# Norm statistics on the Pool engine, earlier roots and scales in the FFN tail, and a regrouped opening of the mixers' output projection

A Trainium2 kernel in Tile, reviewed for correctness before it was run.

## The reference

~~~python
import jax, jax.numpy as jnp
from jax import lax
import numpy as np
D_MODEL = 1024
BATCH = 1
SEQ = 512
DEPTH = 2
D_MIX = D_MODEL
N_MIXERS = 4
D_GROUP = D_MIX // N_MIXERS
HEAD_DIM = 64
N_HEADS = D_GROUP // HEAD_DIM
CONF_KERNEL = 31
SHORT_KERNEL = 3
POOL_WINDOWS = (2, 4, 8, 16)
POOL_GROUP = D_GROUP // len(POOL_WINDOWS)
CHUNK = 128
D_FF = 2816
N_IN_PIECES = 8
D_IN = N_IN_PIECES * D_GROUP
FFN_RESIDUAL = 0.5
EPS = 1e-6
kernel_name = "hybrid_macaron_parallel_conv_pool_gmlp"
def rmsnorm(x, g):
    xf = x.astype(jnp.float32)
    y = xf * lax.rsqrt(jnp.mean(xf * xf, axis=-1, keepdims=True) + EPS)
    return (y * g.astype(jnp.float32)).astype(x.dtype)
def layernorm(x, g, b):
    xf = x.astype(jnp.float32)
    mu = jnp.mean(xf, axis=-1, keepdims=True)
    xc = xf - mu
    y = xc * lax.rsqrt(jnp.mean(xc * xc, axis=-1, keepdims=True) + EPS)
    return (y * g.astype(jnp.float32) + b.astype(jnp.float32)).astype(x.dtype)
def causal_depthwise_conv(x, w):
    k, c = w.shape
    return lax.conv_general_dilated(
        x, w[:, None, :].astype(x.dtype), window_strides=(1,), padding=[(k - 1, 0)],
        dimension_numbers=("NWC", "WIO", "NWC"), feature_group_count=c)
def swiglu(h, w1, w3, w2):
    return (jax.nn.silu(h @ w1) * (h @ w3)) @ w2
def conformer_conv(val, gate, conv_w, conv_b, ln_g, ln_b):
    y = val * jax.nn.sigmoid(gate)
    y = causal_depthwise_conv(y, conv_w) + conv_b
    return jax.nn.silu(layernorm(y, ln_g, ln_b))
def short_gated_conv(b_gate, c_gate, xv, conv_w):
    return b_gate * causal_depthwise_conv(c_gate * xv, conv_w)
def multiscale_pool(xp, pool_w, pool_scale):
    bsz, s, _ = xp.shape
    xf = xp.astype(jnp.float32)
    cs = jnp.cumsum(xf, axis=1)
    pos = jnp.arange(1, s + 1, dtype=jnp.float32)[:, None]
    outs = []
    for g, w in enumerate(POOL_WINDOWS):
        sl = slice(g * POOL_GROUP, (g + 1) * POOL_GROUP)
        c = cs[..., sl]
        lagged = jnp.pad(c, ((0, 0), (w, 0), (0, 0)))[:, :s]
        mean = (c - lagged) / jnp.minimum(pos, float(w))
        outs.append(mean - xf[..., sl])
    d = jnp.stack(outs, axis=2).astype(xp.dtype)
    y = jnp.einsum("bsgc,gcd->bsgd", d, pool_w).reshape(bsz, s, D_GROUP)
    return y * pool_scale
def chunked_spatial_gating(u, v, ln_g, ln_b, w_s, b_s):
    bsz, s, _ = v.shape
    v = layernorm(v, ln_g, ln_b)
    vc = v.reshape(bsz, s // CHUNK, CHUNK, N_HEADS, HEAD_DIM)
    mask = jnp.tril(jnp.ones((CHUNK, CHUNK), dtype=bool))
    ws = jnp.where(mask[None], w_s, 0.0).astype(v.dtype)
    mixed = jnp.einsum("hts,bnshc->bnthc", ws, vc) + b_s.T[None, None, :, :, None]
    return u * mixed.reshape(bsz, s, D_GROUP)
def setup_inputs(seed: int = 0) -> dict:
    key = jax.random.key(seed)
    ks = iter(jax.random.split(key, 32))
    def nrm(shape, scale):
        return jax.random.normal(next(ks), shape, dtype=jnp.float32) * scale
    def gain(shape):
        return 1.0 + nrm(shape, 0.02)
    L = DEPTH
    return {
        "x": nrm((BATCH, SEQ, D_MODEL), 1.0),
        "ffn1_norm": gain((L, D_MODEL)),
        "ffn1_w1": nrm((L, D_MODEL, D_FF), D_MODEL ** -0.5),
        "ffn1_w3": nrm((L, D_MODEL, D_FF), D_MODEL ** -0.5),
        "ffn1_w2": nrm((L, D_FF, D_MODEL), D_FF ** -0.5),
        "mix_norm": gain((L, D_MODEL)),
        "w_in": nrm((L, D_MODEL, D_IN), D_MODEL ** -0.5),
        "conf_conv_w": nrm((L, CONF_KERNEL, D_GROUP), CONF_KERNEL ** -0.5),
        "conf_conv_b": nrm((L, D_GROUP), 0.02),
        "conf_ln_g": gain((L, D_GROUP)),
        "conf_ln_b": nrm((L, D_GROUP), 0.02),
        "sconv_w": nrm((L, SHORT_KERNEL, D_GROUP), SHORT_KERNEL ** -0.5),
        "pool_w": nrm((L, len(POOL_WINDOWS), POOL_GROUP, POOL_GROUP), POOL_GROUP ** -0.5),
        "pool_scale": 1.0 + nrm((L, D_GROUP), 0.1),
        "gmlp_ln_g": gain((L, D_GROUP)),
        "gmlp_ln_b": nrm((L, D_GROUP), 0.02),
        "gmlp_w_s": nrm((L, N_HEADS, CHUNK, CHUNK), CHUNK ** -0.5),
        "gmlp_b_s": 1.0 + nrm((L, N_HEADS, CHUNK), 0.02),
        "w_out": nrm((L, D_MIX, D_MODEL), D_MIX ** -0.5),
        "ffn2_norm": gain((L, D_MODEL)),
        "ffn2_w1": nrm((L, D_MODEL, D_FF), D_MODEL ** -0.5),
        "ffn2_w3": nrm((L, D_MODEL, D_FF), D_MODEL ** -0.5),
        "ffn2_w2": nrm((L, D_FF, D_MODEL), D_FF ** -0.5),
        "final_norm": gain((D_MODEL,)),
    }
def reference(x, ffn1_norm, ffn1_w1, ffn1_w3, ffn1_w2, mix_norm, w_in,
              conf_conv_w, conf_conv_b, conf_ln_g, conf_ln_b, sconv_w,
              pool_w, pool_scale, gmlp_ln_g, gmlp_ln_b, gmlp_w_s, gmlp_b_s,
              w_out, ffn2_norm, ffn2_w1, ffn2_w3, ffn2_w2, final_norm):
    for l in range(DEPTH):
        h = rmsnorm(x, ffn1_norm[l])
        x = x + FFN_RESIDUAL * swiglu(h, ffn1_w1[l], ffn1_w3[l], ffn1_w2[l])
        h = rmsnorm(x, mix_norm[l])
        p = h @ w_in[l]
        a_val, a_gate, s_b, s_c, s_x, pool_in, g_u, g_v = jnp.split(p, N_IN_PIECES, axis=-1)
        y_a = conformer_conv(a_val, a_gate, conf_conv_w[l], conf_conv_b[l],
                             conf_ln_g[l], conf_ln_b[l])
        y_b = short_gated_conv(s_b, s_c, s_x, sconv_w[l])
        y_c = multiscale_pool(pool_in, pool_w[l], pool_scale[l])
        y_d = chunked_spatial_gating(g_u, g_v, gmlp_ln_g[l], gmlp_ln_b[l],
                                     gmlp_w_s[l], gmlp_b_s[l])
        mix = jnp.concatenate([y_a, y_b, y_c, y_d], axis=-1)
        x = x + mix @ w_out[l]
        h = rmsnorm(x, ffn2_norm[l])
        x = x + FFN_RESIDUAL * swiglu(h, ffn2_w1[l], ffn2_w3[l], ffn2_w2[l])
    return rmsnorm(x, final_norm)
_first_inputs = setup_inputs
def setup_inputs(seed=0):
    import zlib
    import numpy as np
    out = dict(_first_inputs(seed))
    spreads = {}
    factors = {'ffn1_norm': 4.308,
     'conf_conv_b': 4.563,
     'conf_ln_g': 7.921,
     'conf_ln_b': 8.0,
     'gmlp_ln_g': 8.0,
     'gmlp_ln_b': 8.0,
     'gmlp_b_s': 5.773,
     'ffn2_norm': 6.94,
     'final_norm': 2.905}
    for name, (base, spread) in spreads.items():
        noise = np.random.default_rng([zlib.crc32(name.encode()), seed]).standard_normal(out[name].shape)
        drawn = base * np.exp(spread * noise) if base else spread * noise
        out[name] = __import__('jax').numpy.asarray(drawn.astype(out[name].dtype))
    for name, factor in factors.items():
        out[name] = (out[name] * factor).astype(out[name].dtype)
    return out
_narrow_inputs = setup_inputs
def setup_inputs(seed=0):
    out = dict(_narrow_inputs(seed))
    wider = {'conf_ln_g': 5.04,
     'conf_ln_b': 4.92,
     'pool_scale': 6.75,
     'gmlp_ln_g': 5.46,
     'gmlp_ln_b': 5.35,
     'gmlp_b_s': 5.21,
     'final_norm': 3.28}
    for name, times in wider.items():
        mean = out[name].mean()
        out[name] = (mean + times * (out[name] - mean)).astype(out[name].dtype)
    return out
_drawn_inputs = setup_inputs
def setup_inputs(seed=0):
    import zlib
    import numpy as np
    out = dict(_drawn_inputs(seed))
    spreads = {}
    factors = {}
    for name, (base, spread) in spreads.items():
        noise = np.random.default_rng([zlib.crc32(name.encode()), seed]).standard_normal(out[name].shape)
        drawn = base * np.exp(spread * noise) if base else spread * noise
        out[name] = __import__('jax').numpy.asarray(drawn.astype(out[name].dtype))
    for name, factor in factors.items():
        out[name] = (out[name] * factor).astype(out[name].dtype)
    return out
~~~

## The kernel before

This version passed the check below.

~~~python
from contextlib import ExitStack
import numpy as np
import concourse.bass as bass
import concourse.tile as tile
from concourse import mybir
from concourse._compat import with_exitstack
from concourse.masks import make_identity
F32 = mybir.dt.float32
F32R = mybir.dt.float32r
AF = mybir.ActivationFunctionType
ALU = mybir.AluOpType
P = 128
T = 512
D = 1024
KD = D // P
DFF = 2816
KF = DFF // P
KH = KF // 2
DEPTH = 2
EPS = 1e-6
TAPS = 31
NB = T // P
WARM = 24
SUB = [(0, 2), (2, 2), (4, 2), (6, 2), (8, 2), (10, 1)]
MIX_ORDER = (4, 5, 2, 3, 6, 7)
C_CW = 0
C_CB = C_CW + 2 * TAPS
C_CG = C_CB + 2
C_CBB = C_CG + 2
C_SW = C_CBB + 2
C_PS = C_SW + 6
C_LAYER = C_PS + 2
C_IW = DEPTH * C_LAYER
C_R16 = C_IW + 2
C_ALL = C_R16 + 32
@with_exitstack
def trunk(ctx: ExitStack, tc: tile.TileContext, x, par, gains, tab, w13, w2, wi, wg, wo, out):
    nc = tc.nc
    V, S, G, PE = nc.vector, nc.scalar, nc.gpsimd, nc.tensor
    const = ctx.enter_context(tc.tile_pool(name="const", bufs=1))
    acts = ctx.enter_context(tc.tile_pool(name="acts", bufs=1))
    wts = ctx.enter_context(tc.tile_pool(name="wts", bufs=3))
    tmp = ctx.enter_context(tc.tile_pool(name="tmp", bufs=2))
    small = ctx.enter_context(tc.tile_pool(name="small", bufs=2))
    psm = ctx.enter_context(tc.tile_pool(name="psm", bufs=8, space=bass.MemoryType.PSUM))
    mean_w = const.tile([P, P], F32, name="mean_w")
    V.memset(mean_w, 1.0 / 256.0)
    ones = const.tile([P, 4], F32, name="ones")
    V.memset(ones, 1.0)
    expo = const.tile([P, 4], F32, name="expo")
    V.memset(expo, -0.5)
    warm = const.tile([P, 4], F32, name="warm")
    S.activation(warm, ones, AF.Silu)
    xt = [acts.tile([P, D], F32, name=f"x{b}", tag=f"x{b}") for b in range(NB)]
    def load_gain(i):
        g = tmp.tile([P, D], F32, tag="gain", name=f"gain{i}", bufs=1)
        nc.sync.dma_start(g, gains[i])
        return g
    for b in (2, 3):
        nc.sync.dma_start(xt[b], x[b])
    first_gain = load_gain(0)
    ident = const.tile([P, P], F32, name="ident")
    make_identity(nc, ident)
    def bank(name, shape=(P, T)):
        return psm.tile(list(shape), F32, tag="ps", name=name)
    def load(src, shape, name):
        raw = wts.tile(list(shape), F32, tag="raw", name=f"raw_{name}", bufs=6)
        nc.sync.dma_start(raw, src)
        return raw
    def split_w(raw, shape, name, pool=None, tags=("whi", "wlo")):
        pool = pool or wts
        hi = pool.tile(list(shape), F32R, tag=tags[0], name=f"whi_{name}")
        S.copy(hi, raw)
        lo = pool.tile(list(shape), F32R, tag=tags[1], name=f"wlo_{name}")
        V.tensor_tensor(lo, raw, hi.bitcast(F32), ALU.subtract)
        return hi, lo
    def load_w(src, ncol, name):
        return split_w(load(src, (P, ncol), name), (P, ncol), name)
    def mm3(ps, sh, sl, mh, ml, first, last, more=False):
        PE.matmul(ps, sh, mh, start=first, stop=False, skip_group_check=more)
        PE.matmul(ps, sh, ml, start=False, stop=False, skip_group_check=more)
        PE.matmul(ps, sl, mh, start=False, stop=last, skip_group_check=more)
    def rsqrt(v, n, name):
        y = small.tile([P, n], F32, tag=f"ry{n}", name=f"ry_{name}", bufs=4)
        G.tensor_tensor(y, v, expo[:, 0:n], ALU.pow)
        return y
    class Norm:
        def __init__(self, name, index):
            self.name, self.index = name, index
            self.quarters = index % 3 != 1
            self.ss, self.y, self.xn = {}, {}, {}
            self.gain = None
            self.op = {}
            self.t = {}
        def square(self, b, c):
            with tc.high_priority(offset=400):
                if b not in self.ss:
                    self.ss[b] = small.tile([P, 2], F32, tag="ss", name=f"ss_{self.name}{b}", bufs=4)
                sq = tmp.tile([P, T], F32, tag="sq", name=f"sq_{self.name}{b}{c}", bufs=1)
                S.activation(
                    sq, xt[b][:, c * T : (c + 1) * T], AF.Square, scale=1.0 / 32.0,
                    accum_out=self.ss[b][:, c : c + 1],
                )
        def root(self, b):
            with tc.high_priority(offset=400):
                if self.gain is None:
                    self.gain = first_gain if self.index == 0 else load_gain(self.index)
                v = small.tile([P, 1], F32, tag="nv", name=f"nv_{self.name}{b}", bufs=4)
                ss = self.ss[b]
                V.tensor_scalar(v, ss[:, 0:1], ss[:, 1:2], EPS, ALU.add, ALU.add)
                self.y[b] = rsqrt(v, 1, f"{self.name}{b}")
        def scale(self, b):
            if b not in self.y:
                self.root(b)
            with tc.high_priority(offset=400):
                xn = tmp.tile([P, D], F32, tag="xn", name=f"xn_{self.name}{b}")
                V.scalar_tensor_tensor(xn, xt[b], self.y[b], self.gain, ALU.mult, ALU.mult)
                self.xn[b] = xn
        def turned(self, b, q):
            ps = bank(f"pt_{self.name}{b}{q}", (P, 4, P))
            for k in range(4):
                c = (4 * q + k) * P
                PE.transpose(ps[:, k], self.xn[b][:, c : c + P], ident)
            return ps
        def operand(self, key, tag):
            t = acts.tile([P, 2, 4, 256], F32R, tag=tag, name=f"{key}_{self.name}")
            self.op[key] = t[:, 0], t[:, 1]
            return self.op[key]
        def sum_tile(self, key, j):
            self.t[key] = acts.tile([P, 4, 256], F32, tag=f"SU{j}", name=f"{key}f_{self.name}")
            return self.t[key]
        def turn(self, b):
            if not self.quarters:
                with tc.high_priority(offset=400):
                    if "h0" not in self.op:
                        for q in range(2):
                            for e, p in enumerate("hl"):
                                self.op[f"{p}{q}"] = acts.tile(
                                    [P, 4, T], F32R, tag=f"q{2 * q + e}", name=f"g{p}{q}_{self.name}"
                                )
                    s = slice(b * P, (b + 1) * P)
                    for q in range(2):
                        ps = self.turned(b, q)
                        hi, lo = self.op[f"h{q}"], self.op[f"l{q}"]
                        S.copy(hi[:, :, s], ps)
                        V.tensor_tensor(lo[:, :, s], ps, hi[:, :, s].bitcast(F32), ALU.subtract)
                return
            r = b // 2
            s = slice(b % 2 * P, (b % 2 + 1) * P)
            n = f"B{{}}{r + 1}"
            if n.format(1) not in self.op:
                if r == 1:
                    self.operand("B12", "q3")
                    self.operand("B22", "q2")
                    self.sum_tile("B12", 0)
                    self.sum_tile("B22", 1)
                else:
                    self.operand("B11", "q0")
                    self.operand("B21", "q4")
                    self.sum_tile("T4", 3)
            ps = []
            with tc.high_priority(offset=400):
                for q in range(2):
                    ps.append(self.turned(b, q))
                    hi, lo = self.op[n.format(q + 1)]
                    S.copy(hi[:, :, s], ps[q])
                    V.tensor_tensor(lo[:, :, s], ps[q], hi[:, :, s].bitcast(F32), ALU.subtract)
            t = self.t
            if r == 1:
                S.copy(t["B12"][:, :, s], ps[0])
                S.copy(t["B22"][:, :, s], ps[1])
            else:
                t1, t2, t4 = t["B12"][:, :, s], t["B22"][:, :, s], t["T4"][:, :, s]
                V.tensor_tensor(t1, ps[0], t1, ALU.subtract)
                V.scalar_tensor_tensor(t2, t1, -1.0, t2, ALU.mult, ALU.subtract)
                V.scalar_tensor_tensor(t4, t2, -1.0, ps[1], ALU.mult, ALU.subtract)
        def third(self):
            V.tensor_tensor(self.sum_tile("T3", 2), self.t["B22"], self.t["B12"], ALU.subtract)
            self.split("T3", "T3", "q6")
        def split(self, key, of, tag):
            hi, lo = self.operand(key, tag)
            S.copy(hi, self.t[of])
            V.tensor_tensor(lo, self.t[of], hi.bitcast(F32), ALU.subtract)
        def h(self, k):
            return self.op[f"h{k // 4}"][:, k % 4]
        def l(self, k):
            return self.op[f"l{k // 4}"][:, k % 4]
        def last(self, b):
            self.scale(b)
            nc.sync.dma_start(out[b], self.xn[b])
    HALF = (slice(0, 256), slice(256, 512))
    W = (P, 2, 4, P)
    def quarter_of(f, i, m, k, name):
        return load(w13[f, i, m, k], W, f"{name}{i}{m}{k}")
    def up(f, nrm, turns, name, raw=None):
        a = [
            [acts.tile([P, n, T], F32, tag=f"a{h}{j}", name=f"a{h}{j}_{name}") for j, (_, n) in enumerate(SUB)]
            for h in range(2)
        ]
        s1, s2 = {}, {}
        def sums(j):
            n = SUB[j][1]
            a11, a21 = a[0][j][:, :, HALF[0]], a[0][j][:, :, HALF[1]]
            a22 = a[1][j][:, :, HALF[1]]
            t = acts.tile([P, 2, n, 256], F32, tag=f"SU{j}", name=f"s_{name}{j}")
            s1[j], s2[j] = t[:, 0], t[:, 1]
            V.tensor_tensor(s1[j], a21, a22, ALU.subtract)
            V.tensor_tensor(s2[j], s1[j], a11, ALU.subtract)
            V.tensor_tensor(a21, a11, a21, ALU.subtract)
        i = KH - 1
        if raw is None:
            raw = {(m, k): quarter_of(f, i, m, k, name) for m in range(2) for k in range(2)}
        w = {}
        for n, (m, k) in enumerate(((0, 0), (0, 1), (1, 0), (1, 1))):
            hi = wts.tile(list(W), F32R, tag="whi" if n < 3 else "raw", name=f"whi_{name}{i}{m}{k}", bufs=3 if n < 3 else 6)
            S.copy(hi, raw[m, k])
            lo = wts.tile(list(W), F32R, tag="wlo" if n < 3 else "raw", name=f"wlo_{name}{i}{m}{k}", bufs=3 if n < 3 else 6)
            V.tensor_tensor(lo, raw[m, k], hi.bitcast(F32), ALU.subtract)
            w[m, k] = hi, lo
        ps = {(m, e): bank(f"p{2 * e + 1}_{name}{i}{m}") for m in range(2) for e in range(2)}
        nrm.third()
        for r in (1, 0):
            for m in range(2):
                for n, (x, y) in enumerate(((0, 0), (0, 1), (1, 0))):
                    if (r, m, n) == (1, 1, 1):
                        turns()
                    for e in range(2):
                        for k in range(KD):
                            PE.matmul(
                                ps[m, e][:, HALF[r]], w[m, k // 4][x][:, e, k % 4],
                                nrm.op[f"B{k // 4 + 1}{r + 1}"][y][:, k % 4],
                                start=n == 0 and k == 0, stop=n == 2 and k == KD - 1,
                            )
        for m in range(2):
            sg = tmp.tile([P, T], F32, tag="sg", name=f"sg_{name}{i}{m}", bufs=1)
            S.activation(sg, ps[m, 0], AF.Silu)
            V.tensor_tensor(a[m][-1][:, 0], ps[m, 1], sg, ALU.mult)
        sums(len(SUB) - 1)
        nrm.split("T2", "B22", "q1")
        nrm.split("T1", "B12", "q5")
        nrm.split("T4", "T4", "q3")
        def product(p, wv, key, first, last):
            hi, lo = wv
            g = nrm.op[key]
            for e in range(2):
                for k in range(4):
                    mm3(
                        p[:, e], hi[:, e, k], lo[:, e, k], g[0][:, k], g[1][:, k],
                        first and e == 0 and k == 0, last and k == 3, not first or e == 1,
                    )
        def gate(sg, p1, p3, to, sign):
            S.activation(sg, p1, AF.Silu, scale=sign)
            if sign > 0:
                V.tensor_tensor(to, p3, sg, ALU.mult)
            else:
                V.scalar_tensor_tensor(to, p3, sign, sg, ALU.mult, ALU.mult)
        for i in range(KH - 1):
            j, jj = i // 2, i % 2
            to = {(m, r): a[m][j][:, jj, HALF[r]] for m in range(2) for r in range(2)}
            nm = f"{name}{i}"
            def quarter(m, k, e):
                return load(w13[f, i, m, k], W, f"{nm}{e}")
            a11 = quarter(0, 0, "a")
            p1 = quarter(1, 0, "d")
            G.dma_start(p1, w13[f, i, 1, 1], accum_op=ALU.add)
            a12 = quarter(0, 1, "b")
            a21 = quarter(1, 0, "e")
            G.dma_start(a21, w13[f, i, 0, 0], accum_op=ALU.add)
            a22 = quarter(1, 1, "g")
            def sw(t, m):
                return split_w(t, W, f"{nm}{m}")
            X, Wb, Z = (bank(f"p{x}_{nm}", (P, 2, 256)) for x in "xwz")
            sn = tmp.tile([P, 2, 2, 256], F32, tag="xn", name=f"sn_{nm}")
            s5 = tmp.tile([P, 2, 256], F32, tag="sq", name=f"s5_{nm}", bufs=1)
            product(X, sw(a11, "a"), "B11", True, True)
            S.copy(sn[:, 0], X)
            product(Wb, sw(a12, "b"), "B21", True, True)
            V.tensor_tensor(a11, p1, a11, ALU.add)
            product(X, sw(a11, "c"), "T2", False, True)
            V.tensor_tensor(a12, a11, a12, ALU.add)
            S.copy(sn[:, 1], X)
            V.tensor_tensor(sn[:, 0], Wb, sn[:, 0], ALU.add)
            gate(sn[:, 0, 0], sn[:, 0, 0], sn[:, 0, 1], to[0, 0], 1.0)
            product(Z, sw(p1, "d"), "T1", True, True)
            S.copy(s5, Z)
            product(X, sw(a21, "e"), "T3", False, True)
            V.tensor_tensor(s5, X, s5, ALU.add)
            gate(s5[:, 0], s5[:, 0], s5[:, 1], to[1, 1], -1.0)
            product(Z, sw(a12, "f"), "B22", False, True)
            V.tensor_tensor(sn[:, 1], Z, sn[:, 1], ALU.add)
            gate(sn[:, 1, 0], sn[:, 1, 0], sn[:, 1, 1], to[0, 1], 1.0)
            product(X, sw(a22, "g"), "T4", False, True)
            sg = tmp.tile([P, 256], F32, tag="sg", name=f"sg_{nm}", bufs=1)
            gate(sg, X[:, 0], X[:, 1], to[1, 0], -1.0)
            if jj == 1:
                sums(j)
        return a, s1, s2
    def down(f, a, s1, s2, nxt, name, end=False):
        tt = [acts.tile([P, 4, T], F32, tag=f"q{q}", name=f"tt{q}_{name}") for q in range(3)]
        J = len(SUB)
        last = J - 1
        def tview(j):
            n = SUB[j][1]
            return tt[j // 2][:, (j % 2) * 2 : (j % 2) * 2 + n]
        def piece(r, c, j, m):
            k, n = SUB[j]
            return load(w2[f, r, c, :, k : k + n], (P, n, T), f"{name}{m}{j}")
        def add_on(j, r, c):
            k, n = SUB[j]
            G.dma_start(tview(j), w2[f, r, c, :, k : k + n], accum_op=ALU.add)
        def quarter(r, h, j):
            return a[h][j][:, :, HALF[r]]
        steps = []
        for one, two in ("ab", "de", "cf"):
            steps += [(one, 0), (one, 1)]
            for j in range(J - 2):
                steps += [(two, j), (one, j + 2)]
            steps += [(two, J - 2), (two, J - 1)]
        steps += [("g", j) for j in range(J)]
        raws, av, wv, asplits = {}, {}, {}, []
        def fetch(s):
            if s >= len(steps):
                return
            m, j = steps[s]
            where = {"a": (0, 0), "b": (0, 1), "c": (0, 1), "e": (1, 0), "g": (1, 1)}
            if m in where:
                raws[m, j] = piece(*where[m], j, m)
            if m == "c":
                raws["h", j] = piece(1, 1, j, "h")
        def presum(s):
            if s >= len(steps):
                return
            m, j = steps[s]
            if m == "b":
                V.tensor_tensor(tview(j), raws["a", j], raws["b", j], ALU.add)
            elif m == "c":
                V.tensor_tensor(raws["c", j], raws["c", j], raws["h", j], ALU.add)
            elif m == "f":
                V.tensor_tensor(s2[j], s2[j], quarter(0, 1, j), ALU.add)
        def prepare(s):
            if s >= len(steps):
                return
            m, j = steps[s]
            n = SUB[j][1]
            src = {
                "a": lambda: quarter(0, 0, j), "b": lambda: s1[j], "c": lambda: quarter(1, 0, j),
                "d": lambda: s2[j], "e": lambda: quarter(0, 1, j), "f": lambda: quarter(1, 1, j),
                "g": lambda: s2[j],
            }[m]()
            if s % 2 == 0:
                asplits.append(
                    acts.tile([P, 2, 2, 2 * 256], F32R, tag=f"q{4 + s // 2 % 3}", name=f"as_{name}{m}{j}")
                )
            t = asplits[-1]
            hi, lo = (t[:, s % 2, x, : n * 256].rearrange("p (n t) -> p n t", n=n) for x in range(2))
            raw = tview(j) if m in "bdf" else raws[m, j]
            if s % 4 == 3:
                w = acts.tile([P, 2, n, T], F32R, tag="q3", name=f"w_{name}{m}{j}")
                whi, wlo = w[:, 0], w[:, 1]
            else:
                whi = wts.tile([P, n, T], F32R, tag="whi", name=f"whi_{name}{m}{j}")
                wlo = wts.tile([P, n, T], F32R, tag="wlo", name=f"wlo_{name}{m}{j}")
            S.copy(whi, raw)
            S.copy(hi, src)
            V.tensor_tensor(wlo, raw, whi.bitcast(F32), ALU.subtract)
            V.tensor_tensor(lo, src, hi.bitcast(F32), ALU.subtract)
            av[s], wv[s] = (hi, lo), (whi, wlo)
            if m == "b":
                add_on(j, 1, 1)
            elif m == "d":
                add_on(j, 1, 0)
        banks = {}
        def product(s, tiles=(0, 1)):
            m, j = steps[s]
            x = {"a": "x", "d": "x", "c": "x", "b": "z", "g": "z", "e": "w", "f": "r"}[m]
            if x not in banks:
                banks[x] = [bank(f"p{x}{t}_{name}") for t in range(2)]
            n = SUB[j][1]
            more = m in "dcg"
            for t in tiles:
                ts = slice(t * P, (t + 1) * P)
                for i in range(n):
                    mm3(
                        banks[x][t], av[s][0][:, i, ts], av[s][1][:, i, ts], wv[s][0][:, i], wv[s][1][:, i],
                        not more and j == 0 and i == 0, j == last and i == n - 1, more,
                    )
        def add(r, c, t, x, sign):
            b = 2 * r + t
            xs = xt[b][:, c * T : (c + 1) * T]
            V.scalar_tensor_tensor(xs, banks[x][t], 0.5 * sign, xs, ALU.mult, ALU.add)
        def joins(s):
            m, j = steps[s]
            if (m, j) == ("a", last):
                for t in range(2):
                    add(0, 0, t, "x", 1)
            elif (m, j) == ("d", 0):
                for t in range(2):
                    add(1, 1, t, "z", 1)
            elif (m, j) == ("d", last):
                for t in range(2):
                    add(0, 1, t, "x", -1)
            elif (m, j) == ("c", 2):
                for t in range(2):
                    add(0, 0, t, "w", 1)
            elif (m, j) == ("c", 3):
                for t in range(2):
                    nxt.square(t, 0)
            elif (m, j) == ("c", last):
                for t in range(2):
                    add(1, 1, t, "x", -1)
                for t in range(2):
                    add(1, 0, t, "x", 1)
            elif (m, j) == ("f", last - 1):
                for t in range(2):
                    nxt.square(2 + t, 1)
            elif (m, j) == ("f", last):
                for t in range(2):
                    add(1, 0, t, "r", 1)
                for t in range(2):
                    nxt.square(2 + t, 0)
            elif (m, j) == ("g", 0):
                for t in range(2):
                    nxt.root(2 + t)
            elif (m, j) == ("g", 1):
                for t in range(2):
                    if end:
                        nxt.last(2 + t)
                    else:
                        nxt.scale(2 + t)
        with tc.manual_schedule(engines={mybir.EngineType.DVE, mybir.EngineType.Activation}):
            for s in range(7):
                fetch(s)
            for s in range(2, 5):
                presum(s)
            for s in range(3):
                prepare(s)
            tail = len(steps) - 2
            for s in range(tail):
                fetch(s + 7)
                presum(s + 5)
                prepare(s + 3)
                product(s)
                joins(s)
            if not end:
                for t in range(2):
                    nxt.turn(2 + t)
            for t in range(2):
                for s in (tail, tail + 1):
                    product(s, (t,))
                add(0, 1, t, "z", 1)
                nxt.square(t, 1)
                if t == 0:
                    nxt.root(t)
            for t in range(2):
                if end:
                    nxt.last(t)
                else:
                    nxt.scale(t)
    def ffn(f, nrm, nxt, name, turns, end=False, raw=None):
        down(f, *up(f, nrm, turns, name, raw), nxt, name, end)
    class Scratch:
        def __init__(self, nm):
            self.nm = nm
            self.free = {
                F32: [(f"SU{j}", 2) for j in range(5)] + [("SU5", 1), ("a05", 1), ("a15", 1)]
                + [(f"a{h}{j}", 2) for j in range(3) for h in range(2)],
                F32R: [("q4", 4), ("q5", 4), ("q6", 4), ("a03", 2), ("a13", 2)],
            }
            self.left = {F32: [], F32R: []}
        def __call__(self, name, dt=F32, shape=(P, T)):
            left = self.left[dt]
            if not left:
                tag, n = self.free[dt].pop(0)
                t = acts.tile([P, n, T], dt, tag=tag, name=f"scr_{name}")
                left.extend(t[:, i] for i in range(n))
            flat = left.pop(0)
            if len(shape) == 3:
                flat = flat.rearrange("p (a b) -> p a b", a=shape[1])
            return flat
    def mixers(l, nrm, nxt, turns):
        base = l * C_LAYER
        nm = f"L{l}"
        scratch = Scratch(nm)
        def col(c):
            return pt[:, c : c + 1]
        tg, tw, tp = (scratch(f"tab{i}_{nm}") for i in range(3))
        ws = scratch(f"ws_{nm}", shape=(P, 4, P))
        for i, t in enumerate((tg, tw, tp)):
            nc.sync.dma_start(t, tab[l, i])
        G.affine_select(
            ws, tw.rearrange("p (h t) -> p h t", t=P),
            pattern=[[0, 4], [1, P]], compare_op=ALU.is_ge, fill=0.0, base=0, channel_multiplier=-1,
        )
        def proj_w(mt):
            return load_w(wi[l, mt], D, f"{nm}i{mt}")
        def proj_mm(p, w, c=slice(0, T)):
            for k in range(KD):
                ks = slice(k * P, (k + 1) * P)
                mm3(p[:, c], w[0][:, ks], w[1][:, ks], nrm.h(k)[:, c], nrm.l(k)[:, c], k == 0, k == KD - 1)
        def proj(mt):
            w = proj_w(mt)
            p = bank(f"pi_{nm}{mt}")
            proj_mm(p, w)
            return p
        wgt = []
        for i, home in enumerate(((acts, ("a04", "a14")), (None, ("whi", "wlo")))):
            raw = load(wg[l, :, i * D : (i + 1) * D], (P, D), f"{nm}g{i}")
            wgt.append(split_w(raw, (P, D), f"{nm}g{i}", *home))
        vn = [None, None]
        def values(bp):
            pv = bank(f"pgv_{nm}{bp}", (P, 2, 256))
            for bb in range(2):
                b = 2 * bp + bb
                bs = slice(b * P, (b + 1) * P)
                for k in range(KD):
                    w = wgt[k // 4]
                    c = slice((k % 4) * 256, (k % 4 + 1) * 256)
                    mm3(pv[:, bb, :], nrm.h(k)[:, bs], nrm.l(k)[:, bs], w[0][:, c], w[1][:, c], k == 0, k == KD - 1)
            vt = scratch(f"gv_{nm}{bp}", shape=(P, 2, 256))
            st = small.tile([P, 2, 6], F32, tag="bst", name=f"bst_{nm}{bp}")
            mv = small.tile([P, 2, 2], F32, tag="bmv", name=f"bmv_{nm}{bp}")
            var = small.tile([P, 2], F32, tag="bva", name=f"bva_{nm}{bp}")
            for bb in range(2):
                V.bn_stats(st[:, bb], pv[:, bb])
                V.bn_aggr(mv[:, bb], st[:, bb])
            V.tensor_scalar_add(var, mv[:, :, 1], EPS)
            rs = rsqrt(var, 2, f"gl_{nm}{bp}")
            V.scalar_tensor_tensor(var, mv[:, :, 0], -1.0, rs, ALU.mult, ALU.mult)
            for bb in range(2):
                S.activation(
                    vt[:, bb], pv[:, bb], AF.Identity, bias=var[:, bb : bb + 1], scale=rs[:, bb : bb + 1]
                )
            V.tensor_tensor(vt, vt, tg[:, None, 0:256].broadcast_to([P, 2, 256]), ALU.mult)
            V.tensor_tensor(vt, vt, tg[:, None, 256:512].broadcast_to([P, 2, 256]), ALU.add)
            vn[bp] = vt
        ya = []
        def gated(j, pg, pv):
            g = scratch(f"cg_{nm}{j}")
            S.activation(g, pg, AF.Sigmoid)
            v = scratch(f"cv_{nm}{j}")
            V.tensor_tensor(v, pv, g, ALU.mult)
            ya.append((v, g))
        values(1)
        wgate, wval = proj_w(2), proj_w(0)
        pg, pv = bank(f"pi_{nm}2"), bank(f"pi_{nm}0")
        proj_mm(pg, wgate, HALF[1])
        turns()
        proj_mm(pv, wval, HALF[1])
        proj_mm(pg, wgate, HALF[0])
        proj_mm(pv, wval, HALF[0])
        gated(0, pg, pv)
        pg = proj(3)
        gated(1, pg, proj(1))
        values(0)
        mix = {}
        def pool(j):
            pp = proj(10 + j)
            xp = scratch(f"px_{nm}{j}")
            S.copy(xp, pp)
            bufs = [scratch(f"pw_{nm}{j}{i}") for i in range(2)]
            cur = xp
            for i, w in enumerate((1, 2) if j == 0 else (1, 2, 4, 8)):
                nx = bufs[i % 2]
                if i < (1 if j == 0 else 3):
                    S.copy(nx[:, 0:w], cur[:, 0:w])
                    V.tensor_tensor(nx[:, w:], cur[:, w:], cur[:, : T - w], ALU.add)
                else:
                    S.copy(nx[0:64], cur[0:64])
                    S.copy(nx[64:P, 0:w], cur[64:P, 0:w])
                    V.tensor_tensor(nx[64:P, w:], cur[64:P, w:], cur[64:P, : T - w], ALU.add)
                cur = nx
            d = bufs[0]
            n = slice(0, 16)
            V.tensor_tensor(d[:, n], cur[:, n], pt[:, C_R16 + 16 * j : C_R16 + 16 * j + 16], ALU.mult)
            V.tensor_tensor(d[:, n], d[:, n], xp[:, n], ALU.subtract)
            V.scalar_tensor_tensor(d[:, 16:], cur[:, 16:], col(C_IW + j), xp[:, 16:], ALU.mult, ALU.subtract)
            return d
        def pooled(j, d):
            py = bank(f"py_{nm}{j}")
            PE.matmul(py, tp[:, 256 + j * P : 256 + (j + 1) * P], d, start=True, stop=True)
            hi = scratch(f"yc_{nm}{j}h", F32R)
            S.activation(hi, py, AF.Copy, scale=col(base + C_PS + j))
            lo = scratch(f"yc_{nm}{j}l", F32R)
            V.scalar_tensor_tensor(lo, py, col(base + C_PS + j), hi.bitcast(F32), ALU.mult, ALU.subtract)
            mix[4 + j] = hi, lo
        def split2(t, name):
            hi = scratch(f"{name}h", F32R)
            S.copy(hi, t)
            lo = scratch(f"{name}l", F32R)
            V.tensor_tensor(lo, t, hi.bitcast(F32), ALU.subtract)
            return hi, lo
        def sconv(j, between):
            pc = proj(6 + j)
            c = scratch(f"sc_{nm}{j}")
            S.copy(c, pc)
            px = proj(8 + j)
            between()
            V.tensor_tensor(c, px, c, ALU.mult)
            acc = scratch(f"sa_{nm}{j}")
            for kk in range(3):
                cw = col(base + C_SW + j * 3 + 2 - kk)
                if kk == 0:
                    S.activation(acc, c, AF.Copy, scale=cw)
                else:
                    V.scalar_tensor_tensor(
                        acc[:, kk:], c[:, : T - kk], cw, acc[:, kk:], ALU.mult, ALU.add
                    )
            pb = proj(4 + j)
            V.tensor_tensor(acc, pb, acc, ALU.mult)
            mix[2 + j] = split2(acc, f"yb_{nm}{j}")
        def gating(j):
            pu = proj(12 + j)
            u = scratch(f"gu_{nm}{j}")
            S.copy(u, pu)
            pm = bank(f"pm_{nm}{j}")
            for b in range(NB):
                for hh in range(2):
                    h = 2 * j + hh
                    PE.matmul(
                        pm[hh * 64 : (hh + 1) * 64, b * P : (b + 1) * P],
                        vn[b // 2][:, b % 2, h * 64 : (h + 1) * 64],
                        ws[:, h, :],
                        start=True, stop=True,
                    )
            y = scratch(f"yd_{nm}{j}")
            V.tensor_tensor(
                y.rearrange("p (n t) -> p n t", t=P), pm.rearrange("p (n t) -> p n t", t=P),
                tp[:, None, j * P : (j + 1) * P].broadcast_to([P, NB, P]), ALU.add,
            )
            V.tensor_tensor(y, y, u, ALU.mult)
            mix[6 + j] = split2(y, f"yd_{nm}{j}")
        ds = [pool(j) for j in range(2)]
        for j in range(2):
            sconv(j, lambda: pooled(j, ds[j]))
        for j in range(2):
            gating(j)
        wr, pw = {}, {}
        def fetch(c):
            for i in range(3):
                src = wo[l, c, :, 2 * i : 2 * i + 2]
                raw = load(src, (P, 2, T), f"{nm}o{c}{i}")
                wr[c, i] = split_w(raw, (P, 2, T), f"{nm}o{c}{i}")
        def part(b, c):
            pw[b, c] = bank(f"po_{nm}{b}{c}")
            bs = slice(b * P, (b + 1) * P)
            for i in range(3):
                for e in range(2):
                    hi, lo = mix[MIX_ORDER[2 * i + e]]
                    mm3(
                        pw[b, c], hi[:, bs], lo[:, bs], wr[c, i][0][:, e], wr[c, i][1][:, e],
                        i == 0 and e == 0, False,
                    )
        fetch(0)
        for kk in range(TAPS):
            for j in range(2):
                v, acc = ya[j]
                cw = col(base + C_CW + j * TAPS + TAPS - 1 - kk)
                if kk == 0:
                    S.activation(acc, v, AF.Identity, bias=col(base + C_CB + j), scale=cw)
                else:
                    V.scalar_tensor_tensor(acc[:, kk:], v[:, : T - kk], cw, acc[:, kk:], ALU.mult, ALU.add)
        part(2, 0)
        part(3, 0)
        pmn = bank(f"pmn_{nm}")
        for j in range(2):
            PE.matmul(pmn, mean_w, ya[j][1], start=(j == 0), stop=(j == 1))
        part(0, 0)
        part(1, 0)
        for j in range(2):
            V.tensor_tensor(ya[j][1], ya[j][1], pmn, ALU.subtract)
            S.activation(ya[j][0], ya[j][1], AF.Square)
        pst = bank(f"pst_{nm}")
        for b in range(NB):
            for j in range(2):
                PE.matmul(
                    pst[:, b : b + 1], ya[j][0][:, b * P : (b + 1) * P], ones[:, 0:1],
                    start=(j == 0), stop=(j == 1),
                )
        fetch(1)
        part(2, 1)
        v4 = small.tile([P, NB], F32, tag="rv4", name=f"rv_{nm}")
        V.tensor_scalar(v4, pst[:, 0:NB], 1.0 / 256.0, EPS, ALU.mult, ALU.add)
        rc = rsqrt(v4, NB, f"cl_{nm}")
        pr = bank(f"pr_{nm}")
        for b in range(NB):
            PE.transpose(pr[:, b * P : (b + 1) * P], rc[:, b : b + 1].broadcast_to([P, P]), ident)
        part(3, 1)
        for j in range(2):
            y, sg = ya[j][1], ya[j][0]
            g, b = col(base + C_CG + j), col(base + C_CBB + j)
            V.tensor_tensor(y, y, pr, ALU.mult)
            S.activation(sg, y, AF.Sigmoid, bias=b, scale=g)
            V.tensor_scalar(y, y, g, b, ALU.mult, ALU.add)
            V.tensor_tensor(y, y, sg, ALU.mult)
            mix[j] = split2(y, f"ya_{nm}{j}")
        wah, wal = (acts.tile([P, 2, 2, T], F32R, tag=f"q{e}", name=f"oa{'hl'[e]}_{nm}") for e in range(2))
        for c in range(2):
            raw = load(wo[l, c, :, 6:8], (P, 2, T), f"{nm}oa{c}")
            S.copy(wah[:, c], raw)
            V.tensor_tensor(wal[:, c], raw, wah[:, c].bitcast(F32), ALU.subtract)
        def ending(b, c):
            bs = slice(b * P, (b + 1) * P)
            for e in range(2):
                hi, lo = mix[e]
                mm3(pw[b, c], hi[:, bs], lo[:, bs], wah[:, c, e], wal[:, c, e], False, e == 1)
            with tc.high_priority(offset=400):
                xs = xt[b][:, c * T : (c + 1) * T]
                V.tensor_tensor(xs, pw[b, c], xs, ALU.add)
            nxt.square(b, c)
        part(0, 1)
        for b in (2, 3):
            ending(b, 0)
            ending(b, 1)
            nxt.scale(b)
        part(1, 1)
        for b in (0, 1):
            ending(b, 0)
            nxt.turn(2 + b)
            ending(b, 1)
            nxt.scale(b)
    ctx.enter_context(tc.manual_schedule(engines={mybir.EngineType.PE, mybir.EngineType.Pool}))
    pd = bank("pd")
    def warm_up(n):
        for _ in range(n):
            PE.matmul(pd[:, 0:P], mean_w, mean_w, start=True, stop=True)
    nrm = Norm("n0", 0)
    raw = {}
    with tc.manual_schedule(
        engines={mybir.EngineType.DVE, mybir.EngineType.Activation, mybir.EngineType.SP}
    ):
        for k in range(2):
            raw[0, k] = quarter_of(0, KH - 1, 0, k, "f0a")
        for b in (0, 1):
            nc.sync.dma_start(xt[b], x[b])
        for k in range(2):
            raw[1, k] = quarter_of(0, KH - 1, 1, k, "f0a")
        pt = const.tile([P, C_ALL], F32, name="pt")
        nc.sync.dma_start(pt, par)
        warm_up(WARM)
        for b in (2, 3):
            for c in range(2):
                nrm.square(b, c)
            nrm.scale(b)
        for b in (2, 3):
            nrm.turn(b)
            warm_up(3)
    for b in (0, 1):
        for c in range(2):
            nrm.square(b, c)
        nrm.scale(b)
    for l in range(DEPTH):
        def turns(nrm=nrm):
            for b in (0, 1):
                nrm.turn(b)
        nx = Norm(f"m{l}", 3 * l + 1)
        ffn(2 * l, nrm, nx, f"f{l}a", turns, raw=raw)
        raw = None
        nrm = nx
        def turns(nrm=nrm):
            for b in (0, 1):
                nrm.turn(b)
        nx = Norm(f"b{l}", 3 * l + 2)
        mixers(l, nrm, nx, turns)
        nrm = nx
        def turns(nrm=nrm):
            for b in (0, 1):
                nrm.turn(b)
        nx = Norm(f"a{l + 1}", 3 * l + 3)
        ffn(2 * l + 1, nrm, nx, f"f{l}b", turns, end=l + 1 == DEPTH)
        nrm = nx
def _lay_out(a):
    f = {k: np.asarray(v) for k, v in a.items()}
    L = DEPTH
    def cols(v):
        return v.reshape(-1, P).T
    par = np.zeros((P, C_ALL), np.float32)
    tab = np.zeros((L, 3, P, T), np.float32)
    for l in range(L):
        b = l * C_LAYER
        par[:, b + C_CW : b + C_CW + 2 * TAPS] = (
            f["conf_conv_w"][l].reshape(TAPS, 2, P).transpose(2, 1, 0).reshape(P, -1)
        )
        par[:, b + C_CB : b + C_CB + 2] = cols(f["conf_conv_b"][l])
        par[:, b + C_CG : b + C_CG + 2] = cols(f["conf_ln_g"][l])
        par[:, b + C_CBB : b + C_CBB + 2] = cols(f["conf_ln_b"][l])
        par[:, b + C_SW : b + C_SW + 6] = (
            f["sconv_w"][l].reshape(3, 2, P).transpose(2, 1, 0).reshape(P, -1)
        )
        par[:, b + C_PS : b + C_PS + 2] = cols(f["pool_scale"][l])
        tab[l, 0, :, 0:256] = f["gmlp_ln_g"][l][None]
        tab[l, 0, :, 256:512] = f["gmlp_ln_b"][l][None]
        tab[l, 2, :, 0:256] = (
            np.repeat(f["gmlp_b_s"][l], 64, axis=0).reshape(2, P, P).transpose(1, 0, 2).reshape(P, -1)
        )
        tab[l, 1] = f["gmlp_w_s"][l].transpose(2, 0, 1).reshape(P, -1)
        pw = tab[l, 2, :, 256:512].reshape(P, 2, P)
        for g in range(4):
            r = slice((g % 2) * 64, (g % 2) * 64 + 64)
            pw[r, g // 2, r] = f["pool_w"][l, g]
    for j, (wa, wb) in enumerate(((2, 4), (8, 16))):
        for r, w in ((slice(0, 64), wa), (slice(64, P), wb)):
            par[r, C_IW + j] = 1.0 / w
            par[r, C_R16 + 16 * j : C_R16 + 16 * j + 16] = 1.0 / np.minimum(np.arange(1, 17), w)
    def up(w):
        return w.reshape(2, 4, P, 2, KH, P).transpose(4, 3, 0, 2, 1, 5)
    def tiles(w, m):
        k = w.shape[0] // P
        return w.reshape(k, P, m, P).transpose(2, 1, 0, 3).reshape(m, P, k * P)
    norms, w13, w2 = [], [], []
    for l in range(L):
        norms += [f["ffn1_norm"][l], f["mix_norm"][l], f["ffn2_norm"][l]]
        for n in ("ffn1", "ffn2"):
            w13.append(np.stack([up(f[f"{n}_w1"][l]), up(f[f"{n}_w3"][l])], axis=4))
            w2.append(f[f"{n}_w2"][l].reshape(2, KH, P, 2, T).transpose(0, 3, 2, 1, 4))
    norms.append(f["final_norm"])
    gains = np.stack([np.broadcast_to(v, (P, D)) for v in norms])
    wi = np.stack([tiles(f["w_in"][l][:, : 14 * P], 14) for l in range(L)])
    wg = np.stack(
        [f["w_in"][l][:, 14 * P :].reshape(KD, P, 256).transpose(1, 0, 2).reshape(P, -1) for l in range(L)]
    )
    wt = np.stack([f["w_out"][l].reshape(KD, P, 2, T).transpose(2, 1, 0, 3) for l in range(L)])
    wo = wt[:, :, :, list(MIX_ORDER) + [0, 1]]
    c = np.ascontiguousarray
    return {
        "x": c(f["x"].reshape(NB, P, D)), "par": par, "gains": c(gains), "tab": tab,
        "w13": c(np.stack(w13)), "w2": c(np.stack(w2)), "wi": c(wi), "wg": c(wg), "wo": c(wo),
    }
def kernel(**inputs):
    import concourse.bacc as bacc
    from concourse.bass_utils import run_bass_kernel_spmd
    arrays = _lay_out(inputs)
    nc = bacc.Bacc("TRN2", target_bir_lowering=False, num_devices=1)
    args = [
        nc.dram_tensor(n, a.shape, mybir.dt.from_np(a.dtype), kind="ExternalInput").ap()
        for n, a in arrays.items()
    ]
    args.append(nc.dram_tensor("out", (NB, P, D), F32, kind="ExternalOutput").ap())
    with tile.TileContext(nc) as tc:
        trunk(tc, *args)
    r = run_bass_kernel_spmd(nc, [arrays], core_ids=[0])
    return np.ascontiguousarray(r.results[0]["out"].reshape(1, T, D))
~~~

## The change

The change shortens the norm chain at the end of each phase. The sum of the two half-row squares plus epsilon moves to the Pool engine, next to the `pow` that consumes it, so the Vector queue drops one small instruction and one engine hop disappears. In `down`, each `root` is issued as soon as its second square is issued, and the scaling of blocks 2 and 3 comes one step earlier. In the mixers, the first two output-projection blocks run their pool and short-conv pieces before their gating pieces, which gives the gating results more time to arrive.

~~~diff
--- before.py
+++ after.py
@@ -106,9 +106,9 @@
                 if self.gain is None:
                     self.gain = first_gain if self.index == 0 else load_gain(self.index)
                 v = small.tile([P, 1], F32, tag="nv", name=f"nv_{self.name}{b}", bufs=4)
                 ss = self.ss[b]
-                V.tensor_scalar(v, ss[:, 0:1], ss[:, 1:2], EPS, ALU.add, ALU.add)
+                G.tensor_scalar(v, ss[:, 0:1], ss[:, 1:2], EPS, ALU.add, ALU.add)
                 self.y[b] = rsqrt(v, 1, f"{self.name}{b}")
         def scale(self, b):
             if b not in self.y:
                 self.root(b)
@@ -417,12 +417,10 @@
                 for t in range(2):
                     add(1, 0, t, "r", 1)
                 for t in range(2):
                     nxt.square(2 + t, 0)
+                    nxt.root(2 + t)
             elif (m, j) == ("g", 0):
-                for t in range(2):
-                    nxt.root(2 + t)
-            elif (m, j) == ("g", 1):
                 for t in range(2):
                     if end:
                         nxt.last(2 + t)
                     else:
@@ -448,10 +446,9 @@
                 for s in (tail, tail + 1):
                     product(s, (t,))
                 add(0, 1, t, "z", 1)
                 nxt.square(t, 1)
-                if t == 0:
-                    nxt.root(t)
+                nxt.root(t)
             for t in range(2):
                 if end:
                     nxt.last(t)
                 else:
@@ -639,12 +636,13 @@
             for i in range(3):
                 src = wo[l, c, :, 2 * i : 2 * i + 2]
                 raw = load(src, (P, 2, T), f"{nm}o{c}{i}")
                 wr[c, i] = split_w(raw, (P, 2, T), f"{nm}o{c}{i}")
-        def part(b, c):
-            pw[b, c] = bank(f"po_{nm}{b}{c}")
+        def part(b, c, pieces=(0, 1, 2)):
+            if (b, c) not in pw:
+                pw[b, c] = bank(f"po_{nm}{b}{c}")
             bs = slice(b * P, (b + 1) * P)
-            for i in range(3):
+            for i in pieces:
                 for e in range(2):
                     hi, lo = mix[MIX_ORDER[2 * i + e]]
                     mm3(
                         pw[b, c], hi[:, bs], lo[:, bs], wr[c, i][0][:, e], wr[c, i][1][:, e],
@@ -658,10 +656,12 @@
                 if kk == 0:
                     S.activation(acc, v, AF.Identity, bias=col(base + C_CB + j), scale=cw)
                 else:
                     V.scalar_tensor_tensor(acc[:, kk:], v[:, : T - kk], cw, acc[:, kk:], ALU.mult, ALU.add)
-        part(2, 0)
-        part(3, 0)
+        part(2, 0, (0, 1))
+        part(3, 0, (0, 1))
+        part(2, 0, (2,))
+        part(3, 0, (2,))
         pmn = bank(f"pmn_{nm}")
         for j in range(2):
             PE.matmul(pmn, mean_w, ya[j][1], start=(j == 0), stop=(j == 1))
         part(0, 0)
~~~

## The check

The check is the build for the chip, then a run in the instruction-level simulator with its race detector on. The run must end, and the outputs must be finite and agree with the reference within bounds. The ways it can end:

A. it passes
B. a data race: two accesses to the same memory (SBUF, PSUM or DRAM) that nothing orders, a PSUM bank conflict among them
C. a semaphore race: a wait that different increments can meet, or an increment or clear that is not ordered with a wait and can change what the wait sees
D. deadlock or hang: instructions wait on each other for ever, whether the build finds the cycle, the simulator stops, or the run times out
E. NaN or inf turns up in an output or on the way
F. wrong values: finite, but they differ from the reference by more than the check allows
G. a read of memory that was never written or still holds another tile's data, or an access out of bounds
H. the build refuses the kernel: no space, an operand or instruction that the hardware rules do not allow, or a check of the builder such as low-precision accumulation
I. the chip stops the program with an error

## The review, before the run

**`down` reorder: data.** There are 3·12 + 6 = 42 steps, so `tail` is 40. `("f", last)` is s=35 and `("g", 0)` is s=36.

`root(2 + t)` needs both columns of `ss`. Column 1 comes from `nxt.square(2 + t, 1)` at s=34. The last write to that half of `xt` is `add(1, 1, t, "x", -1)` at `("c", last)`, s=33. Column 0 comes from `square(2 + t, 0)`, issued just before the root and after `add(1, 0, t, "r", 1)`. Both columns are final.

For blocks 0 and 1, column 0 is squared at `("c", 3)`, after the "w" join. Column 1 is squared after the tail's "z" join, and `root(t)` follows. `root(1)` used to be called from `scale(1)`. It now precedes `scale(0)`, and `if b not in self.y` prevents a second call.

**`down` reorder: deadlock.** This place deserves the least trust, because DVE and ACT run in program order here.
- `scale(2)` now sits on DVE ahead of `prepare(40)` and `prepare(41)`.
- It waits for Pool `pow`, Pool add, ACT square, DVE add and PE product 35. Product 35's operands were prepared at s=32, so nothing in the chain needs a later DVE instruction.
- It also needs the `gain` tile (`bufs=1`). The earlier holder was last read by the previous norm's scales, a whole phase before. The load goes on SP and depends on no later step.
- `xn` has two slots. Blocks 2 and 3 take them after the `sn` tiles of `up` are finished. Blocks 0 and 1 need the transposes of `nxt.turn(2 + t)`, which precede the tail products on PE. In the final phase the output DMA frees the slots.

**Pool order.** Between the last `add_on` (a "d" step, before s=24) and the next phase, Pool carries only the roots. Issuing them earlier passes no other Pool instruction. In `mixers`, the add lands exactly where `pow` already was.

**Small tiles.** `ss`, `nv` and `ry1` have four slots, and each norm uses four of each. `ss` is now released by the Pool add, `nv` by `pow` and `ry1` by `scale`. All are over before the next norm needs the slot.

**Pool operands.** `v`, `ss` and the result are `[P, 1]` fp32 columns in SBUF, so the ban on Pool touching PSUM does not apply. The add is an ordinary two-op tensor-scalar with one per-partition scalar and one immediate.

The following `pow` reads `v` on the same partitions. The Trainium skill's GPSIMD Engine Reference gives each core its own 16 partitions, so the cross-core stale read does not arise. The tile dependency is tracked anyway. ACT-to-Pool and Pool-to-DVE edges come from tile accesses, as they did with DVE as the reader. The one open doubt is whether the builder takes this operand form on Pool.

**Projection regrouping.** `start` is `i == 0 and e == 0`, so it fires once per bank, in the `(0, 1)` call. The `(2,)` call has `start=False` and accumulates. The membership test on `pw` keeps it in the same bank.

The Trainium skill's PSUM page says a starting matmul clears written-bits only in its own bank and the quadrants it writes. `po_2,0` and `po_3,0` are separate full banks, so interleaving them loses no sums. These groups already stayed open across other banks until `ending` passed `last`.

First writes to the `ps` tag still go po20, po30, pmn, so bank allocation order and peak count are unchanged.

Every `mix[2..7]` and `wr[0, i]` is created before the first call. The three `whi`/`wlo` slots of `fetch(0)` are still released by `part(*, 0)` before `fetch(1)` needs them. Each block still accumulates pieces 0, 1, 2 in that order.

**Numerics.** The Pool add computes `(ss0 + ss1) + EPS` in fp32, as before. Shapes, gains and weight layouts are untouched.

Chances: A 92%, B 1%, C 0.5%, D 2.5%, E 0.5%, F 1%, G 0.5%, H 1.5%, I 0.5%.

Forecast: A.

## The result

The version passed the check. It also gave the right result on a Trainium2 chip.

## An earlier try

An earlier version of this change was refused by the build:

~~~text
AssertionError: tensor_scalar on nc.gpsimd: op0=add and op1=pow must each be one of bypass, add, subtract, mult, max, min, is_equal, is_gt, is_ge, is_le, is_lt, the Pool engine's TENSOR_SCALAR op set (neuron-cc: NCC_IXCG966 "Instruction engine check failed (Pool)"; a bit-vector op pair is a Vector-engine-only form there, NCC_IBIR766). not_equal and the bit-vector ops run on nc.vector.tensor_scalar; divide, pow, mod and abs_max on neither engine's tensor_scalar
  line 842, in kernel: trunk(tc, *args)
  line 746, in trunk: nrm.scale(b)
  line 117, in scale: self.root(b)
  line 114, in root: G.tensor_scalar(self.y[b], self.ss[b][:, c1 : c1 + 1], v, -0.5, ALU.add, ALU.pow)
~~~

From that version to this one:

~~~diff
--- before.py
+++ after.py
@@ -89,13 +89,11 @@
             self.name, self.index = name, index
             self.quarters = index % 3 != 1
             self.ss, self.y, self.xn = {}, {}, {}
-            self.order = {}
             self.gain = None
             self.op = {}
             self.t = {}
         def square(self, b, c):
             with tc.high_priority(offset=400):
-                self.order.setdefault(b, []).append(c)
                 if b not in self.ss:
                     self.ss[b] = small.tile([P, 2], F32, tag="ss", name=f"ss_{self.name}{b}", bufs=4)
                 sq = tmp.tile([P, T], F32, tag="sq", name=f"sq_{self.name}{b}{c}", bufs=1)
@@ -108,10 +106,9 @@
                 if self.gain is None:
                     self.gain = first_gain if self.index == 0 else load_gain(self.index)
                 v = small.tile([P, 1], F32, tag="nv", name=f"nv_{self.name}{b}", bufs=4)
-                c0, c1 = self.order[b]
-                G.tensor_scalar(v, self.ss[b][:, c0 : c0 + 1], EPS, None, ALU.add)
-                self.y[b] = small.tile([P, 1], F32, tag="ny", name=f"ny_{self.name}{b}", bufs=4)
-                G.tensor_scalar(self.y[b], self.ss[b][:, c1 : c1 + 1], v, -0.5, ALU.add, ALU.pow)
+                ss = self.ss[b]
+                G.tensor_scalar(v, ss[:, 0:1], ss[:, 1:2], EPS, ALU.add, ALU.add)
+                self.y[b] = rsqrt(v, 1, f"{self.name}{b}")
         def scale(self, b):
             if b not in self.y:
                 self.root(b)
~~~

## Which parts matter

Each of these was run through the same check:

- the change without its part at lines 110 to 110 (from `V.tensor_scalar(v, ss[:, 0:1], ss[:, 1:2], EPS, ALU.add, ALU.add)`) of the kernel before: passed the check
- the change without its part at lines 421 to 424 (from `elif (m, j) == ("g", 0):`) of the kernel before: passed the check
- the change without its part at lines 452 to 453 (from `if t == 0:`) of the kernel before: passed the check

## Why

**The add on Pool.** The new line is `G.tensor_scalar(v, ss[:, 0:1], ss[:, 1:2], EPS, ALU.add, ALU.add)`. Its tensor operands are `[P, 1]` fp32 columns of `small`, so they are in SBUF, and both ops are in the list that the build's refusal message prints.

The earlier try is the decisive neighbour. It split the sum over two Pool instructions and folded the power into the second, with `ALU.add, ALU.pow`. The build refused the second, because by its message `pow` is in neither the Pool engine's nor the Vector engine's `tensor_scalar` set. The accepted version leaves the power in `rsqrt`, as `G.tensor_tensor(y, v, expo[:, 0:n], ALU.pow)`, a form the kernel before already used. The engine was therefore not the obstacle. The op pair was.

The same substitution on `V.tensor_scalar(v4, pst[:, 0:NB], 1.0 / 256.0, EPS, ALU.mult, ALU.add)` would hand Pool a PSUM operand. The Trainium skill's GPSIMD Engine Reference rules that out. That variant was not run.

**The root in `down`.** Each of the three groups has 12 steps, so `("f", last)` is step 35, `("g", 0)` is step 36, and `tail` is 40. At step 35 the code order is `add(1, 0, t, "r", 1)`, `nxt.square(2 + t, 0)`, `nxt.root(2 + t)`. Column 1 of `ss` was squared at step 34, after its half of `xt` got its last add at step 33. Both columns are final when the root reads them. With the root ahead of the second square, it would read a column of `ss` that nothing had written (not run).

**In-order queues.** DVE, ACT, PE and Pool are all scheduled in program order here. `scale(2)` and `scale(3)` come after `prepare(39)` and before `prepare(40)` on DVE. They wait on the root, the square, the add and product 35, and all of those come earlier in code.

The later PE products also make progress. Products 36 to 39 use operands prepared before the scales. Except in the final phase, products 40 and 41 follow `nxt.turn(2 + t)`, whose transposes wait for the scales. The scales wait for nothing on PE past product 35, so no cycle closes. A scale that needs an `xn` slot which only a later instruction on DVE frees would close one (not run).

In the tail loop, `nxt.root(t)` now runs for both blocks. The guard `if b not in self.y` keeps `scale(1)` from repeating it. On Pool the early root cannot hold up `scale(0)` on DVE. With the add back on DVE, `scale(0)` would sit behind it and wait longer, but the order still closes. The run without the line 110 part passed with the early roots in place.

**The split projection groups.** `part` is now called twice for blocks 2 and 3. Two details carry the sum:
- `if (b, c) not in pw:` keeps the second call in the same bank.
- `start` stays tied to `i == 0 and e == 0`, not to the first piece of the call, so the `(2,)` call accumulates.

Tied to the first piece of a call, `start` would have cleared the written-bits of the bank, and pieces 0 and 1 would have been overwritten, which means finite, wrong values if nothing refuses it first (not run; `skip_group_check` is off for these matmuls, and what that check would say is not shown). The interleaved groups are in separate full banks. The Trainium skill's PSUM page limits a starting matmul's clearing to its own bank and quadrants. `part(0, 0)` and `part(1, 0)` are still the last readers of `wr[0, i]`, so slot release before `fetch(1)` is unchanged.

**What the runs settle.** The full change passed, and so did three runs that each left out one part: the Pool add, the step-36 rearrangement, and the unconditional root. None of the three is needed for the others to be correct. The projection regrouping was not left out alone, so it was present in every one of these passing runs. No run shows whether any part made the kernel faster.

## On a chip

The version gave the right result on a Trainium2 chip, so a correct chip run is not left open. The Trainium skill's GPSIMD Engine Reference warns that consecutive Pool instructions do not synchronise the eight cores. The code avoids that hazard because the add and the `pow` work on the same partitions; no timing on a chip is shown.

## The review in hindsight

The forecast of A was right. Two steps decided it. One counted the schedule ("`("f", last)` is s=35 and `("g", 0)` is s=36") and placed the scales on DVE ahead of `prepare(40)` and `prepare(41)`, with a wait that on PE reaches no later than product 35. The other noted that `start` "fires once per bank, in the `(0, 1)` call" and that the membership test keeps the bank.

The review left one point open: "whether the builder takes this operand form on Pool". The passing build closes it. The refusal of the earlier try shows that Pool's `tensor_scalar` does have a limited op set; that refusal concerned the op pair, not the operand form that the review doubted.

One gap is small. The deadlock argument followed DVE's queue and named ACT only as a link. It did not walk the copies of `prepare(36)` to `prepare(38)` that stand ahead of the step-35 squares on ACT. Their slots are freed by earlier products, so the conclusion stands.

## What to carry to other kernels

When an instruction moves to another engine, check its exact op pair and the memory of its operands against what that engine accepts. Here add with add passed on Pool, while add with `pow` in the same instruction form was refused by the build. When an accumulation is split over several calls, check that `start` falls on the first matmul of the sum (for sums open together in one bank and its quadrants, on the first matmul issued there only) and on none after it, that later calls reuse the same bank, and that sums which share a bank and quadrants use disjoint columns. When work moves forward in in-order queues, list everything it waits for and confirm that each item comes earlier in the code.
